# A change to a kernel

A Trainium2 kernel in Tile. Each change is traced through the code before it is run; then its result is given, and at the end why.

## The inputs

From the reference program:

~~~python
D_MODEL = 1024
BATCH = 1
SEQ = 256
DEPTH = 2
HEAD_DIM = 64
N_Q_HEADS = 16
N_KV_HEADS = 4
GROUP = N_Q_HEADS // N_KV_HEADS
WINDOW = 128
BLOCK = 128
ROT_DIM = HEAD_DIM // 4
ROPE_THETA = 500000.0
Q_WIDTH = N_Q_HEADS * HEAD_DIM
KV_WIDTH = N_KV_HEADS * HEAD_DIM
D_RNN = 1024
RNN_BLOCKS = 16
RNN_BW = D_RNN // RNN_BLOCKS
CONV_WIDTH = 4
LRU_C = 8.0
POOL_WINDOWS = (2, 4, 8, 16)
N_POOL_GROUPS = len(POOL_WINDOWS)
D_POOL = 1024
POOL_GW = D_POOL // N_POOL_GROUPS
N_BRANCHES = 3
D_FF = 4 * D_MODEL
EPS = 1e-6
NEG_INF = -1e30
D_IN = Q_WIDTH + 2 * KV_WIDTH + 2 * D_RNN + D_POOL + N_BRANCHES * D_MODEL
SPLITS = tuple(np.cumsum([Q_WIDTH, KV_WIDTH, KV_WIDTH, D_RNN, D_RNN, D_POOL]).tolist())
kernel_name = "hybrid_swa_rglru_pool_gated_block"
_drawn_inputs = setup_inputs
def setup_inputs(seed: int = 0) -> dict:
    key = jax.random.key(seed)
    ks = jax.random.split(key, 24)
    f32 = jnp.float32
    def nrm(k, shape, fan_in):
        return jax.random.normal(k, shape, f32) * (fan_in ** -0.5)
    def gain(k, shape):
        return 1.0 + 0.05 * jax.random.normal(k, shape, f32)
    L = DEPTH
    a0 = jax.random.uniform(ks[11], (L, D_RNN), f32, 0.9, 0.999)
    return {
        "x": jax.random.normal(ks[0], (BATCH, SEQ, D_MODEL), f32),
        "norm_mix_pre": gain(ks[1], (L, D_MODEL)),
        "norm_mix_post": gain(ks[2], (L, D_MODEL)),
        "w_in": nrm(ks[3], (L, D_MODEL, D_IN), D_MODEL),
        "attn_sinks": 0.5 * jax.random.normal(ks[4], (L, N_Q_HEADS), f32),
        "w_attn_br": nrm(ks[5], (L, Q_WIDTH, D_MODEL), Q_WIDTH),
        "conv_w": nrm(ks[6], (L, CONV_WIDTH, D_RNN), CONV_WIDTH),
        "conv_b": 0.01 * jax.random.normal(ks[7], (L, D_RNN), f32),
        "w_rg_a": nrm(ks[8], (L, RNN_BLOCKS, RNN_BW, RNN_BW), RNN_BW),
        "b_rg_a": 0.01 * jax.random.normal(ks[9], (L, D_RNN), f32),
        "w_rg_i": nrm(ks[10], (L, RNN_BLOCKS, RNN_BW, RNN_BW), RNN_BW),
        "b_rg_i": 0.01 * jax.random.normal(ks[12], (L, D_RNN), f32),
        "lru_lambda": jnp.log(a0) - jnp.log1p(-a0),
        "w_rnn_br": nrm(ks[13], (L, D_RNN, D_MODEL), D_RNN),
        "w_pool_groups": nrm(ks[14], (L, N_POOL_GROUPS, POOL_GW, POOL_GW), POOL_GW),
        "pool_scale": gain(ks[15], (L, D_POOL)),
        "w_pool_br": nrm(ks[16], (L, D_POOL, D_MODEL), D_POOL),
        "w_out": nrm(ks[17], (L, D_MODEL, D_MODEL), D_MODEL),
        "norm_mlp_pre": gain(ks[18], (L, D_MODEL)),
        "norm_mlp_post": gain(ks[19], (L, D_MODEL)),
        "w_mlp_up": nrm(ks[20], (L, D_MODEL, D_FF), D_MODEL),
        "w_mlp_down": nrm(ks[21], (L, D_FF, D_MODEL), D_FF),
    }
def setup_inputs(seed=0):
    import zlib
    import numpy as np
    out = dict(_drawn_inputs(seed))
    spreads = {}
    factors = {'attn_sinks': 4.217, 'conv_b': 4.258, 'b_rg_a': 62.322, 'b_rg_i': 39.283}
    for name, (base, spread) in spreads.items():
        noise = np.random.default_rng([zlib.crc32(name.encode()), seed]).standard_normal(out[name].shape)
        drawn = base * np.exp(spread * noise) if base else spread * noise
        out[name] = __import__('jax').numpy.asarray(drawn.astype(out[name].dtype))
    for name, factor in factors.items():
        out[name] = (out[name] * factor).astype(out[name].dtype)
    return out
~~~

## The kernel

This version passes the check below. Parts that the changes do not touch are left out, as marked.

~~~python
from contextlib import ExitStack
import numpy as np
import concourse.bacc as bacc
import concourse.bass as bass
import concourse.tile as tile
from concourse import mybir
from concourse.bass_utils import run_bass_kernel_spmd
F32 = mybir.dt.float32
F32R = mybir.dt.float32r
BF16 = mybir.dt.bfloat16
AF = mybir.ActivationFunctionType
ALU = mybir.AluOpType
PSUM = bass.MemoryType.PSUM
L = 2
D = 1024
T = 256
P = 128
NC_ = 8
EPS = 1e-6
WINDOWS = (2, 4, 8, 16)
HU_COLS = 1024
HP = 200
WARM = (6, 3)
X_AFTER = {0: ((1, 0),), 1: ((0, 1), (1, 1))}
NRAW = 7
NTMP = 28
NHI = 8
MID = 1
CST = 6
ATT = (1, 5, 4, 6)
AHEAD = 2
RGD = 4
FINE = (8, 8)
PLAIN = 6
LAST = 3
UPS = (2, 1, 1, 2, 1, 1, 2, 1, 1, 1)
NBLK = 16
SQRT_2_PI = 0.7978845608028654
ORDER = (
    "pp0 gp0 pp1 pp2 gp1 pp3 yr0 yr1 pg0 pg1 yr2 yr3 bp0 bp1 "
    "xr0 ga0 xr1 xr2 ga1 xr3 ba0 ba1 gr0 gr1 br0 br1"
).split()
KV_ORDER = ((0, 0), (0, 1), (1, 0), (1, 1), (2, 0), (2, 1), (3, 0), (3, 1))
OUT_ORDER = (0, 1, 4, 5, 2, 3, 6, 7)
PG_PRE, PG_MLP, PCONVW, PCONVB, PBA, PBI, PLAM, PSCALE, PSINK = 0, 8, 16, 48, 56, 64, 72, 80, 88
NPAR = 104
def trunk(ctx, tc, x, wts, rgw, par, gpost, eye, ctab, out):
    nc = tc.nc
    V, A, PE, G = nc.vector, nc.scalar, nc.tensor, nc.gpsimd
    const = ctx.enter_context(tc.tile_pool(name="const", bufs=1))
    raws = ctx.enter_context(tc.tile_pool(name="raws", bufs=NRAW))
    his = ctx.enter_context(tc.tile_pool(name="his", bufs=NHI))
    los = ctx.enter_context(tc.tile_pool(name="los", bufs=8))
    acts = ctx.enter_context(tc.tile_pool(name="acts", bufs=2))
    tmp = ctx.enter_context(tc.tile_pool(name="tmp", bufs=NTMP))
    gpool = ctx.enter_context(tc.tile_pool(name="gpool", bufs=1))
    small = ctx.enter_context(tc.tile_pool(name="small", bufs=24))
    psum = ctx.enter_context(tc.tile_pool(name="psum", bufs=8, space=PSUM))
    def hp(fn):
        def run(*a):
            with tc.high_priority(HP):
                return fn(*a)
        return run
    def ttile(shape, dt=F32, nm="t"):
        return tmp.tile(shape, dt, tag="t", name=nm)
    def stile(n, nm="s"):
        return small.tile([P, 16], F32, tag="s", name=nm)[:, 0:n]
    def bank(shape, nm="ps"):
        return psum.tile(shape, F32, tag="b", name=nm)
    def split(hi, lo, src, scale=None):
        if scale is None:
            A.activation(hi, src, AF.Copy)
            V.tensor_tensor(out=lo, in0=src, in1=hi.bitcast(F32), op=ALU.subtract)
        else:
            A.activation(hi, src, AF.Copy, scale=scale)
            V.scalar_tensor_tensor(out=lo, in0=src, scalar=scale, in1=hi.bitcast(F32),
                                   op0=ALU.mult, op1=ALU.subtract)
    def mm3(o, lh, ll, rh, rl, start, stop, **kw):
        PE.matmul(o, lh, rh, start=start, stop=False, **kw)
        PE.matmul(o, lh, rl, start=False, stop=False, **kw)
        PE.matmul(o, ll, rh, start=False, stop=stop, **kw)
    h = const.tile([P, 2, D], F32, name="h")
    idt = const.tile([P, P], F32, name="idt")
    cst = const.tile([P, ctab.shape[1]], F32, name="cst")
    prm = const.tile([P, L, NPAR], F32, name="prm")
    nc.sync.dma_start(h[:, 0, 0:512], x[0:P, 0:512])
    nc.scalar.dma_start(idt[:], eye)
    nc.scalar.dma_start(prm[:], par)
    ident = idt[:]
    mask = cst[:, 0:256]
    rcnt = cst[:, 256:272]
    cos_t = [cst[:, 272 + 16 * i:288 + 16 * i].unsqueeze(1) for i in range(2)]
    sin_t = [cst[:, 304 + 16 * i:320 + 16 * i].unsqueeze(1) for i in range(2)]
    ept = const.tile([P, 1], F32, name="ept")
    V.memset(ept[:], EPS)
    eps = ept[:]
    sqt = const.tile([P, 1], F32, name="sqt")
    A.activation(sqt[:], eps, AF.Sqrt)
    warm = const.tile([P, 512], BF16, name="warm")
    V.memset(warm[:], 0.0)
    ones = const.tile([P, P], F32, name="ones")
    V.memset(ones[:], 1.0)
    wps = bank([P, 512])
    for i in range(WARM[0]):
        PE.matmul(wps[:], warm[:, 0:P], warm[:], start=True, stop=True)
    def warm_up(n):
        for i in range(n):
            PE.matmul(wps[:, 0:256], warm[:, 0:P], idt[:].bitcast(BF16), start=True, stop=True)
    NHU = wts.shape[0]
    st = {"load": 0, "split": 0, "use": 0}
    raw_t, hu_t = {}, {}
    nstr = NBLK - PLAIN
    pair_at = [[(l + 1) * (NHU // L) - 64 + 6 + 2 * j + 2 * (sum(UPS[:j - 1]) + 1 if j else 0) for j in range(nstr)]
               for l in range(L)]
    half = {i + 1 for at in pair_at for i in at}
    per_layer = NHU // L
    fine = {i + l * per_layer for l in range(L) for i in [*range(FINE[0]), *range(per_layer - 64, per_layer - 64 + FINE[1])]}
    def load_to(n):
        while st["load"] < min(n, NHU):
            i = st["load"]
            r = raws.tile([P, HU_COLS], F32, tag="raw", name=f"raw{i}")
            if i == 0:
                for k in range(2):
                    nc.sync.dma_start(r[:, 512 * k:512 * k + 512], wts[i][:, 512 * k:512 * k + 512])
            elif i in half:
                nc.sync.dma_start(r[:, 512:1024], wts[i][:, 512:1024])
            else:
                nc.sync.dma_start(r[:], wts[i])
            raw_t[i] = r
            for tt, part in X_AFTER.get(i, ()):
                sl = slice(512 * part, 512 * part + 512)
                nc.sync.dma_start(h[:, tt, sl], x[tt * P:(tt + 1) * P, sl])
            st["load"] += 1
    def split_to(n):
        while st["split"] < min(n, NHU):
            i = st["split"]
            load_to(i + 1)
            r = raw_t.pop(i)
            wh = his.tile([P, HU_COLS], F32R, tag="wh", name=f"wh{i}")
            wl = los.tile([P, HU_COLS], F32R, tag="wl", name=f"wl{i}")
            parts = 2 if i in fine else 1
            for k in range(parts):
                sl = slice(k * HU_COLS // parts, (k + 1) * HU_COLS // parts)
                split(wh[:, sl], wl[:, sl], r[:, sl])
            hu_t[i] = (wh, wl)
            st["split"] += 1
        load_to(n + NRAW - 1)
    def take(n):
        split_to(st["use"] + n)
        r = [hu_t.pop(st["use"] + i) for i in range(n)]
        st["use"] += n
        return r
    def ahead():
        split_to(st["use"] + AHEAD)
    clock = {"n": 0}
    due = []
    def later(d, fn):
        due.append((clock["n"] + d, fn))
    def tick():
        clock["n"] += 1
        run = [f for n, f in due if n <= clock["n"]]
        due[:] = [(n, f) for n, f in due if n > clock["n"]]
        for f in run:
            f()
    def flush():
        while due:
            tick()
    hb = const.tile([P, L, 16], F32, name="hb")
    kk = const.tile([P, L, 8], F32, name="kk")
    nk2 = const.tile([P, L, 8], F32, name="nk2")
    def channel_consts():
        V.tensor_scalar(hb[:], prm[:, :, PBA:PBA + 16], 0.5, None, op0=ALU.mult)
        lam = prm[:, :, PLAM:PLAM + 8]
        c1 = stile(16).rearrange("p (l c) -> p l c", l=L)
# ... lines 175 to 178 left out
        mx = stile(16).rearrange("p (l c) -> p l c", l=L)
        V.tensor_scalar(c1, lam, -1.0, None, op0=ALU.mult)
        V.tensor_scalar(mx, c1, 0.0, None, op0=ALU.max)
        V.tensor_tensor(out=c1, in0=c1, in1=lam, op=ALU.min)
        A.activation(e, c1, AF.Exp)
        V.tensor_scalar(s, e, 2.0, None, op0=ALU.add)
        V.reciprocal(z, s)
        V.tensor_tensor(out=s, in0=e, in1=z, op=ALU.mult)
        V.tensor_tensor(out=z, in0=s, in1=s, op=ALU.mult)
        V.tensor_scalar(q, z, 1.0 / 17, 1.0 / 15, op0=ALU.mult, op1=ALU.add)
        for n in (13, 11, 9, 7, 5, 3, 1):
            V.tensor_tensor(out=q, in0=q, in1=z, op=ALU.mult)
            V.tensor_scalar(q, q, 1.0 / n, None, op0=ALU.add)
        V.tensor_tensor(out=q, in0=q, in1=s, op=ALU.mult)
        V.scalar_tensor_tensor(out=q, in0=q, scalar=2.0, in1=mx, op0=ALU.mult, op1=ALU.add)
        V.tensor_scalar(kk[:], q, 2.0, None, op0=ALU.mult)
        V.tensor_scalar(nk2[:], q, -4.0, None, op0=ALU.mult)
    def first_features(tt, part):
        tsl = slice(tt * P, (tt + 1) * P)
        ps = bank([P, 4, P])
        for c in range(4):
            PE.transpose(ps[:, c, :], h[:, tt, (4 * part + c) * P:(4 * part + c + 1) * P], ident)
        for c0 in (0, 2):
            for c in range(c0, c0 + 2):
                gain = prm[:, 0, PG_PRE + 4 * part + c:PG_PRE + 4 * part + c + 1]
                A.activation(uh[:, 4 * part + c, tsl], ps[:, c, :], AF.Copy, scale=gain)
                V.scalar_tensor_tensor(out=ul[:, 4 * part + c, tsl], in0=ps[:, c, :], scalar=gain,
                                       in1=uh[:, 4 * part + c, tsl].bitcast(F32), op0=ALU.mult, op1=ALU.subtract)
            yield
    def to_features(tt, src, gain, hi, lo, between=None):
        tsl = slice(tt * P, (tt + 1) * P)
        banks = [bank([P, 4, P]) for _ in range(2)]
        for c in range(8):
            PE.transpose(banks[c // 4][:, c % 4, :], src[c // 4][:, (c % 4) * P:(c % 4 + 1) * P], ident)
        for half in range(2):
# ... lines 214 to 218 left out
            for c in cs:
                V.scalar_tensor_tensor(out=lo[:, c, tsl], in0=banks[half][:, c % 4, :], scalar=gain[:, c:c + 1],
                                       in1=hi[:, c, tsl].bitcast(F32), op0=ALU.mult, op1=ALU.subtract)
    def square_sum(src, acc, scale=1.0):
        junk = ttile([P, 512], nm="junk")
        A.activation(junk[:], src, AF.Square, scale=scale, accum_out=acc)
    def total(ss):
        tot = stile(1)
        V.tensor_tensor(out=tot, in0=ss[:, 0:1], in1=ss[:, 1:2], op=ALU.add)
        return tot
    def square_sums(tt, one=1.0):
        ss = stile(2)
        for i, s in enumerate(halves(tt)):
            square_sum(s, ss[:, i:i + 1], one)
        return ss
    def rsqrt2(ss, late=1):
        b = stile(1)
        V.tensor_scalar(b, ss[:, 1 - late:2 - late], 1.0 / D, EPS, op0=ALU.mult, op1=ALU.add)
        sd = stile(1)
        r = stile(1)
        A.activation(sd, ss[:, late:late + 1], AF.Sqrt, scale=1.0 / D, bias=b)
        V.reciprocal(r, sd)
        return r
    def halves(tt):
        return [h[:, tt, 0:512], h[:, tt, 512:1024]]
# ... lines 244 to 261 left out
    def new_pair(nm):
        return (acts.tile([P, NC_, T], F32R, tag="hi", name=nm + "h"),
                acts.tile([P, NC_, T], F32R, tag="lo", name=nm + "l"))
    def new_normed(nm):
        t = acts.tile([P, 2, NC_, T], F32R, tag="both", name=nm, bufs=1)
        return t[:, 0], t[:, 1], t
    def w_unit2(hus, x2):
        banks = []
        for n in range(2):
            ps = bank([P, 2, T])
            ws = [[hu[i].rearrange("p (k n) -> p k n", k=4)[:, k, n * P:(n + 1) * P] for hu in hus for k in range(4)]
                  for i in range(2)]
            for c in range(8):
                PE.matmul(ps[:], ws[0][c], x2[:, :, c, :], start=c == 0, stop=False)
            for c in range(8):
                PE.matmul(ps[:, 0, :], ws[1][c], x2[:, 0, c, :], start=False, stop=c == 7)
            banks.append(ps)
        return banks
    def joined(o, pss, first):
        for n, ps in enumerate(pss):
            A.activation(o[:, n, :], ps[:, 1, :], AF.Copy)
            V.tensor_tensor(out=o[:, n, :], in0=ps[:, 0, :], in1=o[:, n, :], op=ALU.add)
        if first:
            V.tensor_tensor(out=o, in0=o, in1=row[:].unsqueeze(1).to_broadcast([P, 2, T]), op=ALU.mult)
    def w_unit(hus, xh, xl):
        ps = bank([P, 2, T])
        for n in range(2):
            for i, (wh, wl) in enumerate(hus):
                a = wh.rearrange("p (k n) -> p k n", k=4)
                b = wl.rearrange("p (k n) -> p k n", k=4)
                for k in range(4):
                    c = 4 * i + k
                    mm3(ps[:, n, :], a[:, k, n * P:(n + 1) * P], b[:, k, n * P:(n + 1) * P],
                        xh[:, c, :], xl[:, c, :], c == 0, c == 7)
        return ps
    def s_hu(ps, hu, xh, xl, c0, tt, start, stop):
        wh, wl = hu
        a = wh.rearrange("p (k n) -> p k n", k=2)
        b = wl.rearrange("p (k n) -> p k n", k=2)
        for k in range(2):
            tsl = slice(tt * P, (tt + 1) * P)
            mm3(ps, xh[:, c0 + k, tsl], xl[:, c0 + k, tsl], a[:, k, :], b[:, k, :],
                start and k == 0, stop and k == 1)
    def by_pass(o, xh, xl, wh, wl, tt, mid=None):
        tsl = slice(tt * P, (tt + 1) * P)
        for n, (xx, ww) in enumerate(((xh, wh), (xl, wh), (xh, wl))):
            for c in range(8):
                PE.matmul(o, xx[:, c, tsl], ww[c], start=(n == 0 and c == 0), stop=(n == 2 and c == 7))
                if mid and n == 2 and c == MID:
                    mid()
    uh = ul = u2 = None
    @hp
    def mix_norm(tt):
        rstd = rsqrt2(square_sums(tt))
        u = []
        for x_ in halves(tt):
            t = ttile([P, 512], nm="un")
            V.tensor_scalar(t[:], x_, rstd, None, op0=ALU.mult)
            u.append(t)
        return u
    @hp
    def mix_features(tt, u, l):
        to_features(tt, u, prm[:, l, PG_PRE:PG_PRE + 8], uh, ul)
    uh, ul, u2 = new_normed("u")
    nrm = const.tile([P, 2, 3], F32, name="nrm")
    row = const.tile([P, T], F32, name="row")
    dgs = []
    def first_norm(tt):
        one = stile(1)
        V.tensor_scalar(one, ul[:, 7, tt * P:tt * P + 1].bitcast(F32), 1.0, 1.0, op0=ALU.max, op1=ALU.min)
        ss = square_sums(tt, one)
        r = rsqrt2(ss)
        for i, f in enumerate((1.0, 0.125, 0.5)):
            V.tensor_scalar(nrm[:, tt, i:i + 1], r, f, None, op0=ALU.mult)
        dg = ttile([P, P], nm="dg")
        V.tensor_scalar(dg[:], ident, r, None, op0=ALU.mult)
        dgs.append(dg)
    def norm_row():
        ps = bank([P, T])
        for tt in range(2):
            PE.matmul(ps[:, tt * P:(tt + 1) * P], ones[:], dgs[tt][:], start=True, stop=True)
        A.activation(row[:], ps[:], AF.Copy)
# ... lines 344 to 351 left out
    for l in range(L):
# ... lines 353 to 355 left out
        def rope(t3, tt, nh):
            x16 = t3[:, :, 0:16]
            t1 = ttile([P, nh, 16], nm="rt1")
            t2 = ttile([P, nh, 16], nm="rt2")
            V.tensor_tensor(out=t1[:], in0=x16, in1=cos_t[tt].to_broadcast([P, nh, 16]), op=ALU.mult)
            V.tensor_tensor(out=t2[:, :, 0:8], in0=t3[:, :, 8:16], in1=sin_t[tt][:, :, 0:8].to_broadcast([P, nh, 8]), op=ALU.mult)
            V.tensor_tensor(out=t2[:, :, 8:16], in0=t3[:, :, 0:8], in1=sin_t[tt][:, :, 8:16].to_broadcast([P, nh, 8]), op=ALU.mult)
            V.tensor_tensor(out=x16, in0=t1[:], in1=t2[:], op=ALU.add)
# ... lines 364 to 375 left out
        def q_first():
            pss = [bank([P, 512]) for _ in range(2)]
            for i in range(4):
                hu, = take(1)
                for tt in range(2):
                    s_hu(pss[tt][:], hu, uh, ul, 2 * i, tt, i == 0, i == 3)
                ahead()
            return [qkv_out(1, tt, pss[tt]) for tt in range(2)]
        def qkv_part(ch, tt, hus, mid=None):
            ps = bank([P, 512])
            w = [[t_.rearrange("p (k n) -> p k n", k=2)[:, k, :] for hu in hus for k in range(2) for t_ in hu[i:i + 1]]
                 for i in range(2)]
            by_pass(ps[:], uh, ul, w[0], w[1], tt, mid)
            return qkv_out(ch, tt, ps)
        def qkv_out(ch, tt, ps):
            t = ttile([P, 512], nm="qkv")
            kind = 0 if ch == 0 else 1
            A.activation(t[:], ps[:], AF.Copy, scale=(1.0, 0.125)[kind] if l else nrm[:, tt, kind:kind + 1])
            n = 4 if ch == 0 else 8
            rope(t[:, 0:n * 64].rearrange("p (h d) -> p h d", d=64), tt, n)
            tick()
            return t
        def transpose_qk(toks, c0):
            ps = bank([P, 2, T])
            for j in range(2):
                for tt in range(2):
                    PE.transpose(ps[:, j, tt * P:(tt + 1) * P], toks[tt][:, (c0 + j) * P:(c0 + j + 1) * P], ident)
            t = ttile([P, 2, T], nm="qkT")
            A.activation(t[:], ps[:], AF.Copy)
            return t
# ... lines 406 to 450 left out
            def transp():
                for kt in range(2 if blk else 1):
                    for b in range(2):
                        ps = bank([P, 4, P])
                        for g in range(4):
                            PE.transpose(ps[:, g, :], g8["p"](4 * b + g)[:, kt * P:(kt + 1) * P], ident)
                        t = ttile([P, 4, P], nm="pT")
                        A.activation(t[:], ps[:], AF.Copy)
                        g8[b, kt] = t
            def pv():
                ps = bank([P, 4, P])
                nk = 2 if blk else 1
                for kt in range(nk):
                    for b in range(2):
                        kv = 2 * a + b
                        PE.matmul(ps[b * 64:b * 64 + 64, :, :], vt[kt][:, 256 + kv * 64:256 + kv * 64 + 64],
                                  g8[b, kt][:], start=(kt == 0), stop=(kt == nk - 1))
                sl = slice(blk * P, (blk + 1) * P)
                split(ath[:, 4 * a:4 * a + 4, sl], atl[:, 4 * a:4 * a + 4, sl], ps[:])
            return [scores, transp, pv]
        ath, atl = new_pair("at")
        def q_transposes(a, toks):
            for gp in range(2):
                qT[a, gp] = transpose_qk(toks, 2 * gp)
# ... lines 475 to 558 left out
        def rnn_tail(j, t, av, v):
            A.activation(t[:], t[:], AF.Sqrt, scale=0.25)
            V.tensor_tensor(out=v[:], in0=v[:], in1=t[:], op=ALU.mult)
            for n in range(2):
                V.tensor_tensor_scan(v[:, n, :], av[:, n, :], v[:, n, :], 0.0, ALU.mult, ALU.add)
            V.tensor_tensor(out=v[:], in0=v[:], in1=gel[j][:], op=ALU.mult)
            split(rnh[:, 2 * j:2 * j + 2, :], rnl[:, 2 * j:2 * j + 2, :], v[:], scale=0.5)
# ... lines 566 to 590 left out
        def unit_xr(j):
            rg = ttile([P, 2, 2, P], nm="rg")
# ... lines 593 to 598 left out
            xp = ttile([P, 2, 272], nm="xr")
            nc.gpsimd.memset(xp[:, :, 0:3], 0.0)
            joined(xp[:, :, 3:259], pss, l == 0)
            xc = ttile([P, 2, T], nm="xc")
# ... lines 603 to 612 left out
            xcl = ttile([P, 2, T], F32R, nm="xcl")
            split(xch[:], xcl[:], xc[:])
            later(RGD, lambda j=j, rgs=(rgh, rgl), xs=(xc, xch, xcl): rnn_gates(j, rgs, xs))
        def t_unit(xh, xl, nh):
            ps = [bank([P, 512]) for _ in range(2)]
            for i in range(4):
                hu, = take(1)
                for tt in range(2):
                    s_hu(ps[tt][:], hu, xh, xl, 2 * i, tt, i == 0, i == 3)
# ... lines 622 to 627 left out
        def to_merged(nh, tt):
            ps = bank([P, 4, P])
            for i in range(4):
                PE.transpose(ps[:, i, :], merged[nh, tt][:, i * P:(i + 1) * P], ident)
            cs, tsl = slice(4 * nh, 4 * nh + 4), slice(tt * P, (tt + 1) * P)
            split(mh[:, cs, tsl], ml[:, cs, tsl], ps[:], scale=0.5)
        def gate(br, nh):
            for tt, ps in enumerate(t_unit(uh, ul, nh)):
                th = ttile([P, 512], nm="th")
                A.activation(th[:], ps[:], AF.Tanh, scale=0.5 if l else nrm[:, tt, 2:3])
                ths[br, nh, tt] = th
            ahead()
        def project(br, nh):
            for tt, ps in enumerate(t_unit(*pairs[br], nh)):
                th = ths.pop((br, nh, tt))
                if (nh, tt) not in merged:
                    merged[nh, tt] = m = ttile([P, 512], nm="mg")
                    V.scalar_tensor_tensor(out=m[:], in0=th[:], scalar=1.0, in1=ps[:], op0=ALU.add, op1=ALU.mult)
                else:
                    m = merged[nh, tt]
                    V.scalar_tensor_tensor(out=th[:], in0=th[:], scalar=1.0, in1=ps[:], op0=ALU.add, op1=ALU.mult)
                    V.tensor_tensor(out=m[:], in0=m[:], in1=th[:], op=ALU.add)
                if br == ORDER[-1][1] and nh == 0:
                    later(1, lambda tt=tt: to_merged(0, tt))
            ahead()
        for nm in ORDER:
            kind, j = nm[0:2], int(nm[2])
            if nm == "pg0":
                pmh, pml = new_pair("pm")
            elif nm == "xr0":
                rnh, rnl = new_pair("rn")
            elif nm == "b" + ORDER[-1][1] + "0":
                mh, ml = new_pair("mg")
            pairs = {"p": (pmh, pml), "a": (ath, atl), "r": (rnh, rnl)}
            if kind[0] == "g":
                gate(kind[1], j)
            elif kind[0] == "b":
                project(kind[1], j)
            else:
                {"pp": unit_pp, "pg": unit_pg, "yr": unit_yr, "xr": unit_xr}[kind](j)
        gB = gpool.tile([P, D], F32, tag="g", name="gB")
        nc.sync.dma_start(gB[:], gpost[l, 0])
        mix = [[bank([P, 512]) for _ in range(2)] for _ in range(2)]
        hus = take(8)
        uh, ul, u2 = new_normed("m")
        msq = [None, None]
        def mlp_in(tt):
            hp(to_features)(tt, halves(tt), prm[:, l, PG_MLP:PG_MLP + 8], uh, ul)
            def mean_sq():
                tot = total(square_sums(tt))
                V.tensor_scalar(tot, tot, 1.0 / D, EPS, op0=ALU.mult, op1=ALU.add)
                r2 = stile(1)
                V.reciprocal(r2, tot)
                msq[tt] = r2
            later(3 + tt, mean_sq)
        for tt in range(2):
            for n, i in enumerate(OUT_ORDER):
                if tt == 0 and n in (2, 5):
                    to_merged(1, n // 5)
                if tt == 1 and n == 6:
                    mlp_in(0)
                s_hu(mix[tt][i // 4][:], hus[i], mh, ml, 2 * (i % 4), tt, i % 4 == 0, i % 4 == 3)
            residual(tt, mix[tt], 1.0, gB)
        ahead()
        gB = gpool.tile([P, D], F32, tag="g", name="gB2")
        nc.sync.dma_start(gB[:], gpost[l, 1])
        prods, t8s = {}, {}
        zs, forms, wforms = {}, {}, {}
        def up_first():
            hus = take(4)
            w = [[t_.rearrange("p (k n) -> p k n", k=2)[:, k, :] for hu in hus for k in range(2) for t_ in hu[i:i + 1]]
                 for i in range(2)]
            toks = []
            for j in range(2):
                zs[j] = ttile([P, 2, T], nm="z")
            def hidden_T(tt):
                p2 = bank([P, 4, P])
                for j in range(4):
                    PE.transpose(p2[:, j, :], toks[tt][:, j * P:(j + 1) * P], ident)
                for j in range(2):
                    A.activation(zs[j][:, :, tt * P:(tt + 1) * P], p2[:, 2 * j:2 * j + 2, :], AF.Copy)
            for tt in range(2):
                ps = bank([P, 512])
                by_pass(ps[:], uh, ul, w[0], w[1], tt, mid=(lambda: mlp_in(1)) if tt == 0 else None)
                z = ttile([P, 512], nm="zt")
                A.activation(z[:], ps[:], AF.Relu)
                V.tensor_tensor(out=z[:], in0=z[:], in1=z[:], op=ALU.mult)
                toks.append(z)
            later(1, lambda: hidden_T(0))
            later(1, lambda: hidden_T(1))
        def up(j):
            ps = w_unit(take(2), uh, ul)
            tick()
            z = ttile([P, 2, T], nm="z")
            A.activation(z[:], ps[:], AF.Relu)
            A.activation(z[:], z[:], AF.Square)
            zs[j] = z
        def hidden_forms(j):
            z = zs.pop(j)
            a12, a22, a11, a21 = [z[:, i // 2, (i % 2) * P:(i % 2 + 1) * P] for i in range(4)]
            sm = ttile([P, 4, P], nm="sm")
            V.tensor_tensor(out=sm[:, 0, :], in0=a21, in1=a22, op=ALU.subtract)
            V.tensor_tensor(out=sm[:, 2, :], in0=a11, in1=a21, op=ALU.subtract)
            V.tensor_tensor(out=sm[:, 1, :], in0=sm[:, 0, :], in1=a11, op=ALU.subtract)
            V.tensor_tensor(out=sm[:, 3, :], in0=a12, in1=sm[:, 1, :], op=ALU.add)
            f = acts.tile([P, 2, 7, P], F32R, tag="hi", name="xf")
            zf = z.rearrange("p c t -> p (c t)")[:, 0:384]
            split(f[:, 0, 0:3, :].rearrange("p b t -> p (b t)"), f[:, 1, 0:3, :].rearrange("p b t -> p (b t)"), zf)
            split(f[:, 0, 3:7, :], f[:, 1, 3:7, :], sm[:])
            forms[j] = f
        def dma_sums(j0):
            t = acts.tile([P, 2, 2, 512], F32, tag="lo", name="dsum")
            js = range(j0, min(j0 + 2, nstr))
            for j in js:
                nc.gpsimd.dma_start(t[:, j - j0], wts[pair_at[l][j]].rearrange("p (b n) -> p b n", b=2))
            for j in js:
                nc.gpsimd.dma_start(t[:, j - j0], wts[pair_at[l][j] + 1][:, 0:512].unsqueeze(1).to_broadcast([P, 2, 512]),
                                    accum_op=ALU.add)
                t8s[j] = t[:, j - j0]
        def weight_sums(j):
            load_to(st["split"] + 2)
            assert st["split"] == pair_at[l][j]
            r0, r1 = raw_t.pop(st["split"]), raw_t.pop(st["split"] + 1)
            st["split"] += 2
            st["use"] += 2
            t12 = t8s.pop(j)
            t34 = raws.tile([P, 2, 512], F32, tag="raw", name="t34")
            w1 = (his.tile([P, HU_COLS], F32R, tag="wh", name="dh"), los.tile([P, HU_COLS], F32R, tag="wl", name="dl"))
            w4 = (ttile([P, 512], F32R, nm="bh"), ttile([P, 512], F32R, nm="bl"))
            V.tensor_tensor(out=t34[:, 0, :], in0=t12[:, 0, :], in1=r0[:, 512:1024], op=ALU.add)
            V.tensor_tensor(out=t34[:, 1, :], in0=t34[:, 0, :], in1=r1[:, 512:1024], op=ALU.add)
            split(w1[0][:], w1[1][:], r0[:])
            split(w4[0][:], w4[1][:], r1[:, 512:1024])
            wforms[j] = [w1, w4, (t12, t34)]
            load_to(st["split"] + NRAW - 2)
        def weight_forms(j):
            for t in wforms[j].pop():
                w = (his.tile([P, HU_COLS], F32R, tag="wh", name="sh"), los.tile([P, HU_COLS], F32R, tag="wl", name="sl"))
                split(w[0][:], w[1][:], t.rearrange("p b n -> p (b n)"))
                wforms[j].append(w)
        def down(j, part):
            f = forms[j]
            w1, w4, w2, w3 = wforms[j]
            lo_, up_ = slice(0, 512), slice(512, 1024)
            for p, blk, w, cs in ((1, 2, w1, up_), (3, 6, w1, lo_), (2, 0, w4, lo_), (7, 5, w2, lo_), (5, 3, w2, up_),
                                  (6, 4, w3, lo_), (4, 1, w3, up_))[part]:
                if p not in prods:
                    prods[p] = bank([P, 512], nm="pr")
                first, last = j == 0, j == nstr - 1 and p in (1, 5, 6, 7)
                mm3(prods[p][:], f[:, 0, blk, :], f[:, 1, blk, :], w[0][:, cs], w[1][:, cs], first, last)
        dma_sums(0)
        up_first()
        dma_sums(2)
        split_to(st["use"] + 2)
        up(2)
        weight_sums(0)
        split_to(st["use"] + 2)
        weight_forms(0)
        hidden_forms(0)
        nup = 3
        for j in range(nstr):
            if j % 2 and j + 3 < nstr:
                dma_sums(j + 3)
            for i in range(UPS[j]):
                up(nup)
                nup += 1
                if i == 0 and j + 1 < nstr:
                    weight_sums(j + 1)
                    hidden_forms(j + 1)
                if nup < NBLK:
                    split_to(st["use"] + 2)
                down(j, slice(0, 7) if UPS[j] == 1 else (slice(0, 4), slice(4, 7))[i])
            del forms[j], wforms[j]
            if j + 1 < nstr:
                weight_forms(j + 1)
        def hidden_split(j):
            hid = acts.tile([P, 2, 2, 2, T], F32R, tag="hi" if (j - nstr) % 4 < 2 else "lo", name="hid")
            for i in range(min(2, NBLK - j)):
                split(hid[:, 0, i], hid[:, 1, i], zs.pop(j + i)[:])
                hids[j + i] = hid[:, :, i]
        def drain():
            s1 = ttile([P, 512], nm="s1")
            A.activation(s1[:], prods[1][:], AF.Copy)
            u2, u3, u4, u5 = [ttile([P, 512], nm="us") for _ in range(4)]
            V.tensor_tensor(out=u2[:], in0=prods[6][:], in1=s1[:], op=ALU.add)
            V.tensor_tensor(out=u4[:], in0=prods[5][:], in1=u2[:], op=ALU.subtract)
            V.tensor_tensor(out=u3[:], in0=prods[7][:], in1=u2[:], op=ALU.add)
            V.tensor_tensor(out=u5[:], in0=prods[5][:], in1=u3[:], op=ALU.subtract)
            return [[s1, u4], [u3, u5]]
        def plain(j, hus, tt, nh, c0=0, c1=512):
            for k in range(2):
                wh, wl = hus[k]
                cs, tsl = slice(nh * 512 + c0, nh * 512 + c1), slice(tt * P, (tt + 1) * P)
                last_q = tt == 1 and nh == 1
                mm3(tgt[tt][nh][:, 0:c1 - c0], hids[j][:, 0, k, tsl], hids[j][:, 1, k, tsl], wh[:, cs], wl[:, cs],
                    last_q and k == 0 and (j == nstr or c1 - c0 < 512 and j == NBLK - LAST),
                    k == 1 and (j == NBLK - 1 or last_q and l + 1 == L and j == NBLK - LAST - 1))
        def last_rows(hus):
            ss = stile(4)
            pieces = ((0, 0, 512), (1, 0, 256), (1, 256, 512))
            yg = []
            @hp
            def post(n, nh, c0, c1):
                y = ttile([P, c1 - c0], nm="y")
                V.tensor_tensor(out=y[:], in0=tgt[1][nh][:, 0:c1 - c0], in1=rest[1][nh][:, c0:c1], op=ALU.add)
                junk = ttile([P, c1 - c0], nm="junk")
                A.activation(junk[:], y[:], AF.Square, scale=msq[1], accum_out=ss[:, n:n + 1])
                t = ttile([P, c1 - c0], nm="yg")
                V.scalar_tensor_tensor(out=t[:], in0=y[:], scalar=msq[1], in1=gB[:, nh * 512 + c0:nh * 512 + c1],
                                       op0=ALU.mult, op1=ALU.mult)
                yg.append(t)
                if n == 1:
                    V.tensor_tensor(out=ss[:, 3:4], in0=ss[:, 0:1], in1=ss[:, 1:2], op=ALU.add)
            @hp
            def finish():
                rs = rsqrt2(ss[:, 2:4], late=0)
                for n, q in ((0, nc.sync), (1, nc.scalar), (2, nc.sync)):
                    nh, c0, c1 = pieces[n]
                    sl = slice(nh * 512 + c0, nh * 512 + c1)
                    V.scalar_tensor_tensor(out=h[:, 1, sl], in0=yg[n][:], scalar=rs, in1=h[:, 1, sl],
                                           op0=ALU.mult, op1=ALU.add)
                    q.dma_start(out[P:T, sl], h[:, 1, sl])
            V.tensor_tensor(out=rest[1][1][:], in0=tgt[1][1][:], in1=rest[1][1][:], op=ALU.add)
            for n, (nh, c0, c1) in enumerate(pieces):
                if nh:
                    tgt[1][1] = bank([P, 512], nm="pr")
                for b in range(LAST):
                    plain(NBLK - LAST + b, hus[b], 1, nh, c0, c1)
                post(n, nh, c0, c1)
            finish()
        hids = {}
        tgt = [[prods[2], prods[3]], [prods[4], None]]
        for j in range(nstr, NBLK - LAST):
# ... lines 861 to 864 left out
            for tt in range(2):
                for nh in range(2):
                    if tgt[tt][nh] is None:
                        tgt[tt][nh] = bank([P, 512], nm="pr")
                    plain(j, hus, tt, nh)
            if j == nstr:
                rest = drain()
        for j in range(NBLK - LAST, NBLK):
            if j not in hids:
                hidden_split(j)
        hus = take(2 * LAST)
        un = []
        if l + 1 < L:
            uh, ul, u2 = new_normed("u")
        for tt in range(2):
            if tt == 1 and l + 1 == L:
                last_rows([hus[2 * b:2 * b + 2] for b in range(LAST)])
                break
            for nh in range(2):
                for b in range(LAST):
                    if tt == 1 and nh == 1 and b == LAST - 2 and l + 1 < L:
                        mix_features(0, un[0], l + 1)
                    plain(NBLK - LAST + b, hus[2 * b:2 * b + 2], tt, nh)
            ys = [rest[tt][nh] for nh in range(2)]
            for nh in range(2):
                V.tensor_tensor(out=ys[nh][:], in0=tgt[tt][nh][:], in1=ys[nh][:], op=ALU.add)
            residual(tt, ys, msq[tt], gB)
            if l + 1 < L:
                un.append(mix_norm(tt))
            else:
                for hf in range(2):
                    sl = slice(hf * 512, (hf + 1) * 512)
                    nc.sync.dma_start(out[tt * P:(tt + 1) * P, sl], h[:, tt, sl])
        ahead()
def _w_units(w):
    n = w.shape[1] // 256
    return w.reshape(2, 4, P, n, 256).transpose(3, 0, 2, 1, 4).reshape(2 * n, P, HU_COLS)
def _s_units(w):
    kh, n = w.shape[0] // 256, w.shape[1] // 512
    return w.reshape(kh, 2, P, n, 512).transpose(3, 0, 2, 1, 4).reshape(n, kh, P, HU_COLS)
def _cols(v):
    return np.asarray(v).reshape(-1, P).T
_HEADS = [8 * a + 4 * b + g for a in range(2) for g in range(4) for b in range(2)]
def _constants():
    c = np.zeros((P, 336), np.float32)
    q, k = np.arange(P)[:, None], np.arange(T)[None, :]
    c[:, 0:256] = np.where((k <= q + P) & (k > q), 0.0, -1e30)
    c[:, 256:272] = (1.0 / np.arange(1, 17)).astype(np.float32)
    inv = np.float32(500000.0) ** (-np.arange(0, 16, 2, dtype=np.float32) / np.float32(16))
    ang = np.arange(T, dtype=np.float32)[:, None] * inv[None, :].astype(np.float32)
    cos, sin = np.cos(ang), np.sin(ang)
    for i in range(2):
        sl = slice(i * P, (i + 1) * P)
        c[:, 272 + 16 * i:288 + 16 * i] = np.concatenate([cos[sl], cos[sl]], 1)
        c[:, 304 + 16 * i:320 + 16 * i] = np.concatenate([-sin[sl], sin[sl]], 1)
    return c
def _layout(i):
    qc = np.concatenate([np.arange(hd * 64, hd * 64 + 64) for hd in _HEADS])
    units, rg, par, gp = [], [], [], []
    for l in range(L):
        w = i["w_in"][l]
        o = np.cumsum([0, 1024, 256, 256, 1024, 1024, 1024, 1024, 1024, 1024])
        q, kv, xr, yr, pp = w[:, :1024][:, qc], w[:, 1024:1536], w[:, o[3]:o[4]], w[:, o[4]:o[5]], w[:, o[5]:o[6]]
        ga, gr, gpl = w[:, o[6]:o[7]], w[:, o[7]:o[8]], w[:, o[8]:o[9]]
        units.append(_s_units(kv)[0])
        for u in _s_units(q):
            units.append(u)
        by = {"pg": i["w_pool_groups"][l].reshape(2, 2, 2, P, 256).transpose(0, 3, 1, 2, 4).reshape(2, 1, P, HU_COLS)}
        for nm, m in (("pp", pp), ("yr", yr), ("xr", xr)):
            by[nm] = _w_units(m).reshape(4, 2, P, HU_COLS)
        for nm, m in (("gp", gpl), ("ga", ga), ("gr", gr), ("bp", i["w_pool_br"][l]), ("ba", i["w_attn_br"][l][qc]),
                      ("br", i["w_rnn_br"][l])):
            by[nm] = _s_units(m)
        for nm in ORDER:
            units.append(by[nm[0:2]][int(nm[2])])
        for u in _s_units(i["w_out"][l]):
            units.append(u)
        up = _w_units(i["w_mlp_up"][l]).reshape(NBLK, 2, P, HU_COLS)
        dn = i["w_mlp_down"][l].reshape(NBLK, 2, P, D)
        nstr = NBLK - PLAIN
        pairs = [np.stack([np.concatenate([d[c][:, 512:], d[1 - c][:, :512]], 1) for c in range(2)]) for d in dn]
        units += [_s_units(i["w_mlp_up"][l][:, 0:512])[0], up[2], pairs[0], up[3]]
        nup = 3
        for j in range(nstr):
            for n in range(UPS[j]):
                nup += 1
                if n == 0 and j + 1 < nstr:
                    units.append(pairs[j + 1])
                if nup < NBLK:
                    units.append(up[nup])
        units += [dn[j] for j in range(nstr, NBLK)]
        blk = np.zeros((4, P, 2, 2, P), np.float32)
        for gi, nm in enumerate(("w_rg_a", "w_rg_i")):
            for b in range(16):
                c, s = b // 2, (b % 2) * 64
                blk[c // 2, s:s + 64, gi, c % 2, s:s + 64] = i[nm][l][b]
        rg.append(blk)
        par.append(np.concatenate(
            [_cols(i["norm_mix_pre"][l]), _cols(i["norm_mlp_pre"][l])]
            + [_cols(i["conv_w"][l][t]) for t in range(4)]
            + [_cols(i[n][l]) for n in ("conv_b", "b_rg_a", "b_rg_i", "lru_lambda", "pool_scale")]
            + [np.broadcast_to(i["attn_sinks"][l], (P, 16))], axis=1))
        gp.append([np.broadcast_to(i[n][l], (P, D)) for n in ("norm_mix_post", "norm_mlp_post")])
    f = np.ascontiguousarray
    return {
        "x": f(i["x"].reshape(T, D)),
        "wts": f(np.concatenate(units, 0)),
        "rgw": f(np.stack(rg)),
        "par": f(np.stack(par, 1)),
        "gpost": f(np.array(gp)),
        "eye": np.eye(P, dtype=np.float32),
        "ctab": _constants(),
    }
def kernel(**inputs):
    arrays = _layout({k: np.asarray(v) for k, v in inputs.items()})
    nc = bacc.Bacc("TRN2", target_bir_lowering=False, num_devices=1, dynamic_dma_scratch_size=1024)
    args = [nc.dram_tensor(n, a.shape, mybir.dt.from_np(a.dtype), kind="ExternalInput").ap()
            for n, a in arrays.items()]
    out = nc.dram_tensor("out", (T, D), F32, kind="ExternalOutput").ap()
    with tile.TileContext(nc) as tc, ExitStack() as ctx:
        trunk(ctx, tc, *args, out)
    r = run_bass_kernel_spmd(nc, [arrays], core_ids=[0])
    return r.results[0]["out"].reshape(1, T, D)
~~~

## The check

Each version is built for the chip and then run in the instruction-level simulator with its race detector on. The run must end, and the outputs must be finite and agree with the reference within bounds. A version can fail by a data race, a semaphore race, a deadlock, NaN or inf, wrong values, a read of memory that it has not written, or a refusal by the build. The simulator fills memory that was never written with NaN and refuses most reads of bytes that still belong to an earlier tile. Tile gives a tile its slot at its first write; tiles of one tag take their slots in the order in which the code first writes them, while other ready work may be reordered; a deadlock over slots is found when the kernel is built.

## Change 1, to the kernel above

~~~diff
--- before.py
+++ after.py
@@ -31,10 +31,11 @@
 AHEAD = 2
 RGD = 4
 FINE = (8, 8)
-PLAIN = 6
+PLAIN = 4
 LAST = 3
-UPS = (2, 1, 1, 2, 1, 1, 2, 1, 1, 1)
+UPS = (2, 1, 1, 1, 1, 1, 1, 1, 1, 1, 1, 1)
 NBLK = 16
+BATCH, SUM_AT, SUM_STEP = 2, (4, 2), 3
 SQRT_2_PI = 0.7978845608028654
 ORDER = (
     "pp0 gp0 pp1 pp2 gp1 pp3 yr0 yr1 pg0 pg1 yr2 yr3 bp0 bp1 "
@@ -44,7 +45,7 @@
 OUT_ORDER = (0, 1, 4, 5, 2, 3, 6, 7)
 PG_PRE, PG_MLP, PCONVW, PCONVB, PBA, PBI, PLAM, PSCALE, PSINK = 0, 8, 16, 48, 56, 64, 72, 80, 88
 NPAR = 104
-def trunk(ctx, tc, x, wts, rgw, par, gpost, eye, ctab, out):
+def trunk(ctx, tc, x, wts, dnw, rgw, par, gpost, eye, ctab, out):
     nc = tc.nc
     V, A, PE, G = nc.vector, nc.scalar, nc.tensor, nc.gpsimd
     const = ctx.enter_context(tc.tile_pool(name="const", bufs=1))
@@ -56,6 +57,7 @@
     gpool = ctx.enter_context(tc.tile_pool(name="gpool", bufs=1))
     small = ctx.enter_context(tc.tile_pool(name="small", bufs=24))
     psum = ctx.enter_context(tc.tile_pool(name="psum", bufs=8, space=PSUM))
+    dram = ctx.enter_context(tc.tile_pool(name="dram", bufs=1, space=bass.MemoryType.DRAM))
     def hp(fn):
         def run(*a):
             with tc.high_priority(HP):
@@ -106,26 +108,65 @@
     def warm_up(n):
         for i in range(n):
             PE.matmul(wps[:, 0:256], warm[:, 0:P], idt[:].bitcast(BF16), start=True, stop=True)
-    NHU = wts.shape[0]
+    nstr = NBLK - PLAIN
+    sums = {(l, j): dram.tile([BATCH, 2, P, HU_COLS], F32, name=f"sums{l}_{j}")
+            for l in range(L) for j in range(0, nstr, BATCH)}
+    def sums_copy(l, j0):
+        t = sums[l, j0]
+        nc.sync.dma_start(t[:, 0], dnw[l, j0:j0 + BATCH, 0])
+        nc.sync.dma_start(t[:, 1, :, 0:512], dnw[l, j0:j0 + BATCH, 0, :, 512:1024])
+        nc.sync.dma_start(t[:, 1, :, 512:1024], dnw[l, j0:j0 + BATCH, 1, :, 512:1024])
+    def sums_add(l, j0, step):
+        t = sums[l, j0]
+        for k in range(BATCH):
+            if step == 0:
+                dst = t[k, 0].rearrange("p (b n) -> p b n", b=2)
+                src = dnw[l, j0 + k, 1, :, 0:512].unsqueeze(1).to_broadcast([P, 2, 512])
+            elif step == 1:
+                dst, src = t[k, 1, :, 0:512], t[k, 0, :, 0:512]
+            else:
+                dst, src = t[k, 1, :, 512:1024], t[k, 1, :, 0:512]
+            nc.gpsimd.dma_start(dst, src, accum_op=ALU.add)
     st = {"load": 0, "split": 0, "use": 0}
     raw_t, hu_t = {}, {}
-    nstr = NBLK - PLAIN
-    pair_at = [[(l + 1) * (NHU // L) - 64 + 6 + 2 * j + 2 * (sum(UPS[:j - 1]) + 1 if j else 0) for j in range(nstr)]
-               for l in range(L)]
-    half = {i + 1 for at in pair_at for i in at}
-    per_layer = NHU // L
-    fine = {i + l * per_layer for l in range(L) for i in [*range(FINE[0]), *range(per_layer - 64, per_layer - 64 + FINE[1])]}
+    stream, fine = [], set()
+    n_w = iter(range(wts.shape[0]))
+    for l in range(L):
+        def plain_units(n):
+            stream.extend((wts[next(n_w)], HU_COLS) for _ in range(n))
+        def pair(j):
+            stream.extend([(dnw[l, j, 0], HU_COLS), (dnw[l, j, 1, :, 512:1024], 512)])
+        def sum_units(j):
+            stream.extend((sums[l, j // BATCH * BATCH][j % BATCH, i], HU_COLS) for i in range(2))
+        fine |= set(range(len(stream), len(stream) + FINE[0]))
+        plain_units(wts.shape[0] // L - 4 - 2 * (NBLK - 2) - 2 * PLAIN)
+        fine |= set(range(len(stream), len(stream) + FINE[1]))
+        plain_units(6)
+        pair(0)
+        plain_units(2)
+        sum_units(0)
+        nup = 3
+        for j in range(nstr):
+            for i in range(UPS[j]):
+                nup += 1
+                if i == 0 and j + 1 < nstr:
+                    pair(j + 1)
+                if nup < NBLK:
+                    plain_units(2)
+            if j + 1 < nstr:
+                sum_units(j + 1)
+        plain_units(2 * PLAIN)
+    NHU = len(stream)
     def load_to(n):
         while st["load"] < min(n, NHU):
             i = st["load"]
             r = raws.tile([P, HU_COLS], F32, tag="raw", name=f"raw{i}")
+            src, n = stream[i]
             if i == 0:
                 for k in range(2):
-                    nc.sync.dma_start(r[:, 512 * k:512 * k + 512], wts[i][:, 512 * k:512 * k + 512])
-            elif i in half:
-                nc.sync.dma_start(r[:, 512:1024], wts[i][:, 512:1024])
+                    nc.sync.dma_start(r[:, 512 * k:512 * k + 512], src[:, 512 * k:512 * k + 512])
             else:
-                nc.sync.dma_start(r[:], wts[i])
+                nc.sync.dma_start(r[:, 0:n], src)
             raw_t[i] = r
             for tt, part in X_AFTER.get(i, ()):
                 sl = slice(512 * part, 512 * part + 512)
@@ -136,11 +177,15 @@
             i = st["split"]
             load_to(i + 1)
             r = raw_t.pop(i)
-            wh = his.tile([P, HU_COLS], F32R, tag="wh", name=f"wh{i}")
-            wl = los.tile([P, HU_COLS], F32R, tag="wl", name=f"wl{i}")
+            n = stream[i][1]
+            if n == HU_COLS:
+                wh = his.tile([P, HU_COLS], F32R, tag="wh", name=f"wh{i}")
+                wl = los.tile([P, HU_COLS], F32R, tag="wl", name=f"wl{i}")
+            else:
+                wh, wl = ttile([P, n], F32R, nm="bh"), ttile([P, n], F32R, nm="bl")
             parts = 2 if i in fine else 1
             for k in range(parts):
-                sl = slice(k * HU_COLS // parts, (k + 1) * HU_COLS // parts)
+                sl = slice(k * n // parts, (k + 1) * n // parts)
                 split(wh[:, sl], wl[:, sl], r[:, sl])
             hu_t[i] = (wh, wl)
             st["split"] += 1
@@ -650,8 +695,15 @@
                 if br == ORDER[-1][1] and nh == 0:
                     later(1, lambda tt=tt: to_merged(0, tt))
             ahead()
-        for nm in ORDER:
+        for k, nm in enumerate(ORDER):
             kind, j = nm[0:2], int(nm[2])
+            for j0 in range(0, nstr, BATCH):
+                k0 = SUM_AT[l] + SUM_STEP * (j0 // BATCH)
+                if k == k0:
+                    sums_copy(l, j0)
+                for step in range(3):
+                    if k == k0 + 1 + step:
+                        sums_add(l, j0, step)
             if nm == "pg0":
                 pmh, pml = new_pair("pm")
             elif nm == "xr0":
@@ -691,7 +743,7 @@
         ahead()
         gB = gpool.tile([P, D], F32, tag="g", name="gB2")
         nc.sync.dma_start(gB[:], gpost[l, 1])
-        prods, t8s = {}, {}
+        prods = {}
         zs, forms, wforms = {}, {}, {}
         def up_first():
             hus = take(4)
@@ -715,8 +767,8 @@
                 toks.append(z)
             later(1, lambda: hidden_T(0))
             later(1, lambda: hidden_T(1))
-        def up(j):
-            ps = w_unit(take(2), uh, ul)
+        def up(j, hus=None):
+            ps = w_unit(hus or take(2), uh, ul)
             tick()
             z = ttile([P, 2, T], nm="z")
             A.activation(z[:], ps[:], AF.Relu)
@@ -735,36 +787,6 @@
             split(f[:, 0, 0:3, :].rearrange("p b t -> p (b t)"), f[:, 1, 0:3, :].rearrange("p b t -> p (b t)"), zf)
             split(f[:, 0, 3:7, :], f[:, 1, 3:7, :], sm[:])
             forms[j] = f
-        def dma_sums(j0):
-            t = acts.tile([P, 2, 2, 512], F32, tag="lo", name="dsum")
-            js = range(j0, min(j0 + 2, nstr))
-            for j in js:
-                nc.gpsimd.dma_start(t[:, j - j0], wts[pair_at[l][j]].rearrange("p (b n) -> p b n", b=2))
-            for j in js:
-                nc.gpsimd.dma_start(t[:, j - j0], wts[pair_at[l][j] + 1][:, 0:512].unsqueeze(1).to_broadcast([P, 2, 512]),
-                                    accum_op=ALU.add)
-                t8s[j] = t[:, j - j0]
-        def weight_sums(j):
-            load_to(st["split"] + 2)
-            assert st["split"] == pair_at[l][j]
-            r0, r1 = raw_t.pop(st["split"]), raw_t.pop(st["split"] + 1)
-            st["split"] += 2
-            st["use"] += 2
-            t12 = t8s.pop(j)
-            t34 = raws.tile([P, 2, 512], F32, tag="raw", name="t34")
-            w1 = (his.tile([P, HU_COLS], F32R, tag="wh", name="dh"), los.tile([P, HU_COLS], F32R, tag="wl", name="dl"))
-            w4 = (ttile([P, 512], F32R, nm="bh"), ttile([P, 512], F32R, nm="bl"))
-            V.tensor_tensor(out=t34[:, 0, :], in0=t12[:, 0, :], in1=r0[:, 512:1024], op=ALU.add)
-            V.tensor_tensor(out=t34[:, 1, :], in0=t34[:, 0, :], in1=r1[:, 512:1024], op=ALU.add)
-            split(w1[0][:], w1[1][:], r0[:])
-            split(w4[0][:], w4[1][:], r1[:, 512:1024])
-            wforms[j] = [w1, w4, (t12, t34)]
-            load_to(st["split"] + NRAW - 2)
-        def weight_forms(j):
-            for t in wforms[j].pop():
-                w = (his.tile([P, HU_COLS], F32R, tag="wh", name="sh"), los.tile([P, HU_COLS], F32R, tag="wl", name="sl"))
-                split(w[0][:], w[1][:], t.rearrange("p b n -> p (b n)"))
-                wforms[j].append(w)
         def down(j, part):
             f = forms[j]
             w1, w4, w2, w3 = wforms[j]
@@ -775,31 +797,27 @@
                     prods[p] = bank([P, 512], nm="pr")
                 first, last = j == 0, j == nstr - 1 and p in (1, 5, 6, 7)
                 mm3(prods[p][:], f[:, 0, blk, :], f[:, 1, blk, :], w[0][:, cs], w[1][:, cs], first, last)
-        dma_sums(0)
         up_first()
-        dma_sums(2)
         split_to(st["use"] + 2)
         up(2)
-        weight_sums(0)
-        split_to(st["use"] + 2)
-        weight_forms(0)
+        wforms[0] = take(2)
+        next_up = take(2)
+        wforms[0] += take(2)
         hidden_forms(0)
         nup = 3
         for j in range(nstr):
-            if j % 2 and j + 3 < nstr:
-                dma_sums(j + 3)
             for i in range(UPS[j]):
-                up(nup)
+                up(nup, next_up)
                 nup += 1
                 if i == 0 and j + 1 < nstr:
-                    weight_sums(j + 1)
+                    wforms[j + 1] = take(2)
                     hidden_forms(j + 1)
                 if nup < NBLK:
-                    split_to(st["use"] + 2)
+                    next_up = take(2)
                 down(j, slice(0, 7) if UPS[j] == 1 else (slice(0, 4), slice(4, 7))[i])
             del forms[j], wforms[j]
             if j + 1 < nstr:
-                weight_forms(j + 1)
+                wforms[j + 1] += take(2)
         def hidden_split(j):
             hid = acts.tile([P, 2, 2, 2, T], F32R, tag="hi" if (j - nstr) % 4 < 2 else "lo", name="hid")
             for i in range(min(2, NBLK - j)):
@@ -920,7 +938,7 @@
     return c
 def _layout(i):
     qc = np.concatenate([np.arange(hd * 64, hd * 64 + 64) for hd in _HEADS])
-    units, rg, par, gp = [], [], [], []
+    units, dnw, rg, par, gp = [], [], [], [], []
     for l in range(L):
         w = i["w_in"][l]
         o = np.cumsum([0, 1024, 256, 256, 1024, 1024, 1024, 1024, 1024, 1024])
@@ -943,15 +961,8 @@
         dn = i["w_mlp_down"][l].reshape(NBLK, 2, P, D)
         nstr = NBLK - PLAIN
         pairs = [np.stack([np.concatenate([d[c][:, 512:], d[1 - c][:, :512]], 1) for c in range(2)]) for d in dn]
-        units += [_s_units(i["w_mlp_up"][l][:, 0:512])[0], up[2], pairs[0], up[3]]
-        nup = 3
-        for j in range(nstr):
-            for n in range(UPS[j]):
-                nup += 1
-                if n == 0 and j + 1 < nstr:
-                    units.append(pairs[j + 1])
-                if nup < NBLK:
-                    units.append(up[nup])
+        units += [_s_units(i["w_mlp_up"][l][:, 0:512])[0], *up[2:]]
+        dnw.append(pairs[:nstr])
         units += [dn[j] for j in range(nstr, NBLK)]
         blk = np.zeros((4, P, 2, 2, P), np.float32)
         for gi, nm in enumerate(("w_rg_a", "w_rg_i")):
@@ -969,6 +980,7 @@
     return {
         "x": f(i["x"].reshape(T, D)),
         "wts": f(np.concatenate(units, 0)),
+        "dnw": f(np.array(dnw)),
         "rgw": f(np.stack(rg)),
         "par": f(np.stack(par, 1)),
         "gpost": f(np.array(gp)),
~~~

### Trace

1. The diff, hunk by hunk.
   - Constants: `PLAIN` 6 to 4, so `nstr` goes 10 to 12. `UPS` now has 12 entries; `BATCH, SUM_AT, SUM_STEP` are new.
   - `trunk` gains `dnw`; a DRAM pool `dram` (bufs=1) is added.
   - `sums` holds DRAM tiles of [2, 2, 128, 1024]; `sums_copy` fills them on the sync queue and `sums_add` accumulates on gpsimd.
   - `stream` replaces direct indexing of `wts`; `fine` is rebuilt; `NHU = len(stream)`.
   - `load_to` takes `src, n = stream[i]` (tag "raw").
   - `split_to` takes `n = stream[i][1]` and gives 512-wide units tiles of tag "t" instead of "wh"/"wl".
   - The ORDER loop issues the copies and additions.
   - `up` accepts `hus`; `dma_sums`, `weight_sums` and `weight_forms` go; the MLP loop uses `take(2)`.
   - `_layout` moves the pairs from `wts` to `dnw`.

2. `UPS` and the blocks. The entries sum to 2 + 11 = 13, and `nup` starts at 3, so `up` covers 3 to 15, and `up_first` and `up(2)` cover 0 to 2. Plain blocks are 12 to 15. `range(nstr, NBLK - LAST)` is only j = 12, which still reaches `if j == nstr: rest = drain()`. Counts agree.

3. The host layout. Per layer: kv 4, q 8, ORDER 74 (nine kinds of 8 units, and pg with 2), out 8, first up 4, `up[2:]` 28, plain 8, in all 134. The stream's first section is 134 - 4 - 28 - 8 = 94 = 4 + 8 + 74 + 8. Then 6, then 2, then the rest of the ups, then 8. With 12 pairs (24) and 12 sums (24) a layer has 182 stream units, so `NHU` = 364. The argument order `x, wts, dnw, rgw` matches the dictionary.

4. Sum arithmetic. Step 0 adds `dnw[l, j0 + k, 1, :, 0:512]` to both halves of `t[k, 0]`, the old t12. Step 1 adds `t[k, 0, :, 0:512]` to the copied upper half of pair row 0, the old `t34[:, 0]`. Step 2 adds that to the upper half of row 1, the old `t34[:, 1]`. Shapes [128, 2, 512] and [128, 512] match. The accumulating DMAs sit on gpsimd, which the Trainium skill's DMA page requires for accumulation. Values agree, if each step sees the one before.

5. When are the sums made? Layer 0 has `k0` = 4, 7, 10, 13, 16, 19, with the last addition at k = 22; layer 1 ends at k = 20. ORDER has 26 entries, so every step is issued within its layer's loop. A load that runs only `NRAW` - 1 ahead would come later. Whether it does is decided by `load_to`.

6. `load_to`, by hand. The header is `def load_to(n):` with `while st["load"] < min(n, NHU):`, and the body now runs `src, n = stream[i]`. That `n` is the parameter. Suppose the first call is `load_to(1)`: trip one has load = 0 < min(1, 364); unit 0 sets n = 1024; load becomes 1. Trip two tests 1 < min(1024, 364), which is true. Middle trip, unit 101, the narrow half of pair 0: n = 512, test 102 < min(512, 364), true. Last trip: unit 363, then 364 < 364 is false. Is there another `n` that saves the bound? No line restores it. One call issues all 364 loads.

7. `split_to`, by hand. Its loop is `while st["split"] < min(n, NHU):`, and the body has `n = stream[i][1]`. The first unit sets n = 1024, so the loop likewise runs to 364. By the first `take` of any size the splits of all 364 units are therefore written in the code, before its caller's first matmul on a stream weight. The names `n` in `sl` and in `parts` use the width correctly, but the bound is gone. `NRAW`, `AHEAD` and the 8 slots of "wh" no longer pace the program order.

8. What of the loads of `sums`? Unit 104 is `sums[0, 0][0, 0]` (94 + 6 + 2 + 2 = 104). Its load is issued in that first burst, while `sums_copy(0, 0)` is first called at k = 4 of ORDER. No earlier line writes these DRAM bytes. So in program order the tile is read before its first write, and any tracked dependency would run from the read to the later copy, not from the additions to the read. That is a read of unwritten memory if the schedule ever reaches it.

9. Can the burst be scheduled at all? Wide splits take "wh" slots: wh0 to wh7 fill the 8, and wh8 waits for the matmuls on unit 0. That alone is no cycle, as the matmuls may go ahead of later splits. The narrow splits matter: unit 101 writes `wh, wl = ttile([P, n], F32R, nm="bh"), ...`, tag "t". They come in the code before all `ttile` tiles of the kv and q outputs, since the burst precedes the first caller's matmuls. Tiles of a tag are first written in code order, so `t = ttile([P, 512], nm="qkv")` in `qkv_out` cannot be written until the narrow tiles of the burst are.

10. Follow the other way. The burst holds 24 narrow units, hence 48 "t" tiles against `NTMP` = 28 slots, and the first bh needs raw unit 101. Raw tiles pass through 7 slots in order, so raw 101 needs raw 94 split. That split writes wh94, which needs a "wh" slot: wh86, used by the output projection of layer 0 (units 86 to 93), has to be released by its matmuls. Those read `mh`, `ml`, made from attention, hence from the qkv tiles. So bh waits for the output projection, that waits for qkv, and qkv waits for bh in the order of tag "t". `kv_first` is left out, but `q_first` shows `take(1)` before `qkv_out`, so the order holds for the q tiles in any case.

11. Does anything break the cycle? Spare "t" slots do not, as the order of first writes binds even with slots free. `del forms[j], wforms[j]` only drops Python names. Even if the first bh could be written, all 48 narrow tiles would contend for 28 slots ahead of qkv, and their readers are in `down`, which depends on qkv. The cycle stays.

12. Remaining places. With correct bounds the "wh" peak would be 3 for `wforms[j]`, 2 for the up, 1 for the new pair and 2 for the next up: 8 slots, which fits. `hid` uses "hi" for j = 12 and "lo" for j = 14, and `xf` no longer meets `dsum`. The DRAM tiles carry distinct names; no fault is shown there.

13. Weighing. Two faults follow from the shadowed `n`: the slot cycle of steps 9 to 11, and the read of `sums` before any write of step 8. The cycle is over slots and is met when the kernel is built, before the simulator can execute a read, and it stands on every schedule. The read would be named first only if tracing itself refuses a read of an unwritten DRAM tile, which the Trainium skill does not say. The forecast is a deadlock at build time, with the unwritten read as second candidate.

Verdict before the run: it deadlocks (chance of passing: 2 in 100).

### Result

The version deadlocked.

~~~text
DeadlockException: Deadlock detected!
Tile wh16_948 (needed by I-950, InstActivation from kernel.py::74) is waiting for a slot of tag 'wh' of pool 'his' (bufs=8); all of that tag's slots are held by wh10_924, wh11_928, wh12_932, wh13_936, wh14_940, wh15_944, wh8_916, wh9_920.
Tile raw23_174 (needed by I-175, InstDMACopy from kernel.py::169) is waiting for a slot of tag 'raw' of pool 'raws' (bufs=7); all of that tag's slots are held by raw16_160, raw17_162, raw18_164, raw19_166, raw20_168, raw21_170, raw22_172.
Tile gB2_4792 (needed by I-4793, InstDMACopy from kernel.py::745) is waiting for a slot of tag 'g' of pool 'gpool' (bufs=1); all of that tag's slots are held by gB_4615.
If the tiles on a line above must be live at the same time, raise bufs= for their tag or give some of them another tag.
  line 996, in kernel: with tile.TileContext(nc) as tc, ExitStack() as ctx:
~~~

## Trying a fix

Steps 6 and 7 found it: `n` is overwritten in both loops. The unpaced burst is the message: wh16 finds wh8 to wh15 in all 8 slots, raw23 waits behind raw16 to raw22, and gB2 behind gB. Step 9's slot order likely blocks the release.

~~~diff
--- before.py
+++ after.py
@@ -162,10 +162,10 @@
             i = st["load"]
             r = raws.tile([P, HU_COLS], F32, tag="raw", name=f"raw{i}")
-            src, n = stream[i]
+            src, cols = stream[i]
             if i == 0:
                 for k in range(2):
                     nc.sync.dma_start(r[:, 512 * k:512 * k + 512], src[:, 512 * k:512 * k + 512])
             else:
-                nc.sync.dma_start(r[:, 0:n], src)
+                nc.sync.dma_start(r[:, 0:cols], src)
             raw_t[i] = r
             for tt, part in X_AFTER.get(i, ()):
@@ -178,13 +178,13 @@
             load_to(i + 1)
             r = raw_t.pop(i)
-            n = stream[i][1]
-            if n == HU_COLS:
+            cols = stream[i][1]
+            if cols == HU_COLS:
                 wh = his.tile([P, HU_COLS], F32R, tag="wh", name=f"wh{i}")
                 wl = los.tile([P, HU_COLS], F32R, tag="wl", name=f"wl{i}")
             else:
-                wh, wl = ttile([P, n], F32R, nm="bh"), ttile([P, n], F32R, nm="bl")
+                wh, wl = ttile([P, cols], F32R, nm="bh"), ttile([P, cols], F32R, nm="bl")
             parts = 2 if i in fine else 1
             for k in range(parts):
-                sl = slice(k * n // parts, (k + 1) * n // parts)
+                sl = slice(k * cols // parts, (k + 1) * cols // parts)
                 split(wh[:, sl], wl[:, sl], r[:, sl])
             hu_t[i] = (wh, wl)
~~~

With `cols` for the width, the bounds hold again: loads run at most 6 units past the split, and the loads of `sums` come in the code after their additions. In the MLP loop at most 6 "wh" tiles are live against 8 slots, and the stream order matches the `take` calls. The risk left is the chain of copies and accumulations in DRAM, which the deadlock kept from running, and the left-out lines. Chance of passing: 83 in 100.

The patched version passed the check.

The pass confirms that restoring the bound in both loops removes the deadlock, and that the chain of DRAM copies and additions agrees with the reference; the patched version was not run on a chip. The patch cures the fault and gives up no part of the change. The two renamings were run together, so neither is proven alone. The block on release through tag "t" was marked likely, since it rests partly on left-out lines.

## Why change 1 failed

A Python parameter assigned in a loop's body changes the next test of that loop where the test reads it: `min(n, NHU)` reads the new `n`, here a tile width. Before the change neither `load_to` nor `split_to` assigned its `n`, so the caller's count kept loads and splits within the pools' slots.

On a chip. The build stops while the instructions are being ordered, so no program exists and nothing reaches a chip.

The trace in hindsight. The trace's forecast was right. Steps 6 and 7 decided it by running the overwritten `n` by hand; steps 9 to 11 gave the likely cycle through tag "t". Two asides are false. Step 7: "The names `n` in `sl` and in `parts`"; `parts = 2 if i in fine else 1` reads no `n`. Step 12: "`xf` no longer meets `dsum`"; `xf` was tagged "hi" and `dsum` "lo", so they never shared a tag. Step 12's peak of 8 counts the 2 tiles of an up beside the next up's 2; the up's matmuls come earlier in the code, so 6 is the most that must be live at once, as the try counts.

Step 10 follows the chain to `wh94` and `wh86`, whereas the build reported an earlier tile of that tag; the longer chain is consistent but not named. Step 10 noted that `kv_first` is left out and rested its order on the printed `q_first`.

Step 8's read of `sums` before its copy was not run. The patched version lacks it: unit 104 is loaded only once the bound nears it, after the last addition at k = 22 of layer 0. The result settles step 13's doubt: the build stopped first.

To carry over. When a change adds an assignment inside a loop, check whether it rebinds a name that the loop's condition or a later line of the function reads, as `load_to(n + NRAW - 1)` does after the loop of `split_to`. Then run the bound by hand past the first trip that rebinds it.
